# A change to a kernel

A Trainium2 kernel in raw Bass. Each change is traced through the code before it is run; then its result is given, and at the end why.

## The inputs

From the reference program:

~~~python
D_MODEL = 1024
BATCH = 1
SEQ = 256
DEPTH = 1
N_MEM = 256
D_LRU = D_MODEL // 2
LRU_BLOCKS = 8
LRU_BLOCK_DIM = D_LRU // LRU_BLOCKS
CONV_WIDTH = 4
LRU_C = 8.0
D_ATTN = D_MODEL - D_LRU
ATTN_HEADS = 8
ATTN_HEAD_DIM = D_ATTN // ATTN_HEADS
MOBA_BLOCK = 256
MOBA_TOPK = 3
MOBA_Q_CHUNK = 16
D_IN = 2 * D_LRU + 3 * D_ATTN
CROSS_HEADS = 4
CROSS_HEAD_DIM = D_MODEL // CROSS_HEADS
PEER_KEYS = 128
PEER_EXPERTS = PEER_KEYS * PEER_KEYS
PEER_HEADS = 8
PEER_TOPK = 16
PEER_QDIM = 256
PEER_HALF = PEER_QDIM // 2
PEER_TOKEN_CHUNK = 128
PEER_V_SCALE = 0.5
EPS = 1e-6
NEG = -1e30
kernel_name = "hymba_rglru_moba_peer_block"
_drawn_inputs = setup_inputs
def setup_inputs(seed: int = 0) -> dict:
    key = jax.random.key(seed)
    ks = jax.random.split(key, 32)
    def normal(k, shape, scale):
        return jax.random.normal(k, shape, jnp.float32) * scale
    def gain(k, shape):
        return 1.0 + normal(k, shape, 0.02)
    L = DEPTH
    u_a = jax.random.uniform(ks[8], (L, D_LRU), jnp.float32, minval=0.9, maxval=0.999)
    p_a = u_a ** (1.0 / LRU_C)
    lru_lambda = jnp.log(p_a) - jnp.log1p(-p_a)
    return {
        "x": normal(ks[0], (BATCH, SEQ, D_MODEL), 1.0),
        "mem": normal(ks[1], (BATCH, N_MEM, D_MODEL), 1.0),
        "ln_mix_g": gain(ks[2], (L, D_MODEL)),
        "w_in": normal(ks[3], (L, D_MODEL, D_IN), D_MODEL ** -0.5),
        "conv_w": normal(ks[4], (L, CONV_WIDTH, D_LRU), CONV_WIDTH ** -0.5),
        "conv_b": normal(ks[5], (L, D_LRU), 0.01),
        "lru_wa": normal(ks[6], (L, LRU_BLOCKS, LRU_BLOCK_DIM, LRU_BLOCK_DIM), LRU_BLOCK_DIM ** -0.5),
        "lru_ba": normal(ks[7], (L, D_LRU), 0.01),
        "lru_wx": normal(ks[9], (L, LRU_BLOCKS, LRU_BLOCK_DIM, LRU_BLOCK_DIM), LRU_BLOCK_DIM ** -0.5),
        "lru_bx": normal(ks[10], (L, D_LRU), 0.01),
        "lru_lambda": lru_lambda,
        "gn_lru_g": gain(ks[11], (L, D_LRU)),
        "gn_attn_g": gain(ks[12], (L, D_ATTN)),
        "w_out": normal(ks[13], (L, D_MODEL, D_MODEL), D_MODEL ** -0.5),
        "ln_cross_g": gain(ks[14], (L, D_MODEL)),
        "ln_mem_g": gain(ks[15], (L, D_MODEL)),
        "w_cq": normal(ks[16], (L, D_MODEL, D_MODEL), D_MODEL ** -0.5),
        "w_ck": normal(ks[17], (L, D_MODEL, D_MODEL), D_MODEL ** -0.5),
        "w_cv": normal(ks[18], (L, D_MODEL, D_MODEL), D_MODEL ** -0.5),
        "w_co": normal(ks[19], (L, D_MODEL, D_MODEL), D_MODEL ** -0.5),
        "ln_ffn_g": gain(ks[20], (L, D_MODEL)),
        "peer_wq": normal(ks[21], (L, D_MODEL, PEER_HEADS * PEER_QDIM), D_MODEL ** -0.5),
        "peer_subkeys": normal(ks[22], (L, PEER_HEADS, 2, PEER_KEYS, PEER_HALF), PEER_HALF ** -0.5),
        "peer_u": normal(ks[23], (L, PEER_EXPERTS, D_MODEL), D_MODEL ** -0.5),
        "peer_v": normal(ks[24], (L, PEER_EXPERTS, D_MODEL), PEER_V_SCALE),
        "ln_final_g": gain(ks[25], (D_MODEL,)),
    }
def setup_inputs(seed=0):
    import zlib
    import numpy as np
    out = dict(_drawn_inputs(seed))
    spreads = {}
    factors = {'lru_ba': 8.0,
     'lru_bx': 6.934,
     'gn_lru_g': 2.789,
     'ln_cross_g': 7.406,
     'ln_mem_g': 6.05,
     'ln_final_g': 7.841,
     'ln_ffn_g': 8.0}
    for name, (base, spread) in spreads.items():
        noise = np.random.default_rng([zlib.crc32(name.encode()), seed]).standard_normal(out[name].shape)
        drawn = base * np.exp(spread * noise) if base else spread * noise
        out[name] = __import__('jax').numpy.asarray(drawn.astype(out[name].dtype))
    for name, factor in factors.items():
        out[name] = (out[name] * factor).astype(out[name].dtype)
    return out
~~~

## The kernel

This version passes the check below. Parts that the changes do not touch are left out, as marked.

~~~python
from contextlib import ExitStack
import concourse.bass as bass
from concourse import mybir
F32 = mybir.dt.float32
F32R = mybir.dt.float32r
U32 = mybir.dt.uint32
ALU = mybir.AluOpType
ACT = mybir.ActivationFunctionType
X = mybir.AxisListType.X
XY = mybir.AxisListType.XY
ds = bass.ds
P = 128
T, D = 256, 1024
TT, DC = T // P, D // P
LC = 4
HEADS, DH = 8, 64
CHEADS, CDH = 4, 256
PH, TOPK, KEYS = 8, 16, 128
CONV = 4
EPS = 1e-6
NEG = -1e30
LOWEST = -3.0e38
# ... lines 23 to 29 stand in the diff
NPAR = _at
UNITS = ([("w_in", WCOL * i, "cols") for i in range(8)] + [("w_in", WCOL * i, "rows") for i in range(8, 10)]
         + [("w_ck", WCOL * i, "cols") for i in range(4)] + [("w_cv", WCOL * i, "rows") for i in range(3)]
# ... lines 33 to 37 left out
WRAW = 4
POOL_LOW = (U_CQ, U_PQ)
# ... lines 40 to 48 stand in the diff
SETS = ((0, 0, 64, 8), (0, 64, 64, 8), (1, 0, 32, 4), (1, 32, 32, 4))
BATCHES = ((0, 0, 1), (0, 1, 3), (0, 3, 5), (0, 5, PH), (1, 0, PH))
EARLY = 2
PARTS0 = 14
# ... lines 53 to 59 stand in the diff
        def at(name, off, shape, dt=F32):
            return nc.alloc_sbuf_tensor_at(name, [P] + shape, dt, offset=base + off)
# ... lines 62 to 94 stand in the diff
        eq = at("eq", m, [2, TOPK, TOPK])
        rwork = at("rwork", m + 2 * K, [P])
        topv = at("topv", m + 2 * K + 512, [3, TOPK])
        topi = at("topi", m + 2 * K + 704, [3, TOPK], U32)
        posu = at("posu", m + 2 * K + 896, [2, TOPK], U32)
        dest = at("dest", m + 3 * K + 512, [PH * TOPK])
# ... lines 101 to 103 left out
        tcol = at("tcol", m, [8]); m += 32
# ... lines 105 to 113 left out
        xs = at("xs", 88 * K, [TT, D])
# ... lines 115 to 129 left out
        bank = [ctx.enter_context(nc.psum_tensor(f"bank{i}", [P, 512], F32)) for i in range(4, 8)]
        acc = ctx.enter_context(nc.psum_tensor("acc", [P, 4, 512], F32))
        SS, RS = 0, 16
        ND = 32
        SP = 48
# ... lines 135 to 144 stand in the diff
        s_sq, s_var, s_std, s_t0, s_res, s_xs, s_tr, s_th, s_tl = (sem(n) for n in (
            "s_squares", "s_variance", "s_deviation", "s_tile0_mm", "s_residual", "s_scaled", "s_transposed", "s_t_high", "s_t_low"))
        s_rcp = sem("s_reciprocal")
        s_pool, s_dve = sem("s_pool_chain"), sem("s_dve_chain")
        s_spe, s_spc = sem("s_softplus_exp"), sem("s_softplus_done")
        s_cv, s_lg, s_sg, s_at, s_b2, s_sqr, s_y = (sem(n) for n in (
# ... lines 151 to 158 left out
        s_sca = [sem(f"s_scattered{i}") for i in range(len(SETS))]
        s_kt, s_kte = sem("s_key_cols_mm"), sem("s_key_cols")
        s_oi, s_ojq, s_oja, s_gm, s_gw, s_fx = (sem(n) for n in (
            "s_onehot_i", "s_sq_distance", "s_onehot_j", "s_route_mm", "s_route_placed", "s_late_gelu_used"))
        s_wb = [sem(f"s_wmap{i}") for i in range(2)]
# ... lines 164 to 172 stand in the diff
        def rows(ap):
            return ap.rearrange("(t p) d -> p t d", p=P)
        wd = {n: a.rearrange("(c p) n -> p c n", p=P) for n, a in w.items()}
        vd = v.rearrange("(i q j) d -> q i j d", i=KEYS, j=2)
# ... lines 177 to 199 left out
        def eslot(k, part, second):
            return (hl[:, 0], hl[:, 1], hl2, hl3v if second else hl3u)[k][:, part]
        wz = wmap.rearrange("(p a n) o -> p a (n o)", p=P, n=512)
        wm = wmap.rearrange("(i j t) o -> i j (t o)", i=KEYS, t=WT)
# ... lines 204 to 210 stand in the diff
        @block.sync
        def _(sp):
            for t in range(TT):
                sp.dma_start(xr[:, t], x[P * t:P * t + P, :]).then_inc(s_x[t], 16)
            sp.dma_start(pars[:], par).then_inc(s_par, 16)
            sp.dma_start(wraw[:, 0, 0:4], wd["w_in"][:, 0:4, 0:WCOL]).then_inc(s_w0, 16)
            sp.dma_start(wraw[:, 0, 4:8], wd["w_in"][:, 4:8, 0:WCOL]).then_inc(s_wr[0], 16)
            def unit(u):
# ... lines 219 to 221 left out
                sp.dma_start(wraw[:, u % WRAW], wd[name][:, :, c0:c0 + WCOL]).then_inc(s_wr[u % WRAW], 16)
            unit(1)
# ... lines 224 to 230 stand in the diff
                    sp.dma_start(bd[q, k, :, q], src[half::2].rearrange("m d e -> d m e")).then_inc(s_bd, 16)
            for u in range(WRAW, NU):
                unit(u)
                if u % 2 == 0 and u // 2 - U_CK // 2 in range(NZERO):
                    z = (u - U_CK) // 2
                    n = KEYS * WT // 512 // NZERO
                    sp.dma_start(wz[:, z * n:z * n + n], zeros[:].unsqueeze(1).broadcast_to([P, n, 512])).then_inc(s_zero, 16)
                if u == U_CO + 1:
                    sp.dma_start(keys[:], keys_t).then_inc(s_keys, 16)
# ... lines 240 to 273 stand in the diff
            nc.gpsimd.memset(zeros[:], 0.0).then_inc(s_const, 1)
            nc.gpsimd.memset(ident[:], 0.0).then_inc(s_pool, 1)
# ... lines 276 to 281 left out
            nc.gpsimd.affine_select(out=mask[:, P:3 * P], in_=mask[:, P:3 * P], compare_op=ALU.is_ge, fill=NEG, base=P,
                                    pattern=[[-1, 2 * P]], channel_multiplier=1).then_inc(s_const, 1)
            nc.gpsimd.iota(iota[:], pattern=[[1, P]], base=0, channel_multiplier=0,
                           allow_small_or_imprecise_dtypes=True).then_inc(s_const, 1)
            nc.gpsimd.memset(ones[:], 1.0).then_inc(s_const, 1)
# ... lines 287 to 292 stand in the diff
            pool.wait_ge(s_gss, 1)
            add(r_[:, 0], r_[:, 1]).then_inc(s_gad, 1)
            add(r_[:, 2], r_[:, 3]).then_inc(s_gad, 1)
            pool.wait_ge(s_gad, 2)
            add(r_[:, 0], r_[:, 2]).then_inc(s_gad, 1)
# ... lines 298 to 306 left out
            for b, (t, h0, h1) in enumerate(BATCHES):
                pool.wait_ge(s_gr, b + 1)
                for h in range(h0, h1):
                    for k in (2 * t, 2 * t + 1):
                        nr = SETS[k][3]
                        if h:
                            pool.wait_ge(s_sca[k], 16 * nr * h)
                        for r in range(nr):
                            nc.gpsimd.indirect_dma_start(
                                out=wmap, out_offset=bass.IndirectOffsetOnAxis(ap=set_ranks(widx, k)[:, h, r:r + 1], axis=0),
                                in_=set_ranks(gate, k)[:, h, r:r + 1], in_offset=None, compute_op=ALU.add).then_inc(s_sca[k], 16)
# ... lines 318 to 332 stand in the diff
                act.wait_ge(s_wr[u % WRAW], 16 * (u // WRAW + 1))
                if u >= 2:
                    act.wait_ge(s_wmm, u - 1)
                nc.scalar.activation(wsp[:, u % 2, 0], wraw[:, u % WRAW], ACT.Copy).then_inc(s_wh, 1)
# ... lines 337 to 341 left out
            def take_out(u):
                act.wait_ge(s_wmm, u + 1)
                dst = unit_dst(u)
# ... lines 345 to 353 left out
            def squares(n, t, src, junk):
                nc.scalar.activation(junk[:, t], src[:, t], ACT.Square,
                                     accum_out=stat[:, SS + 2 * n + t:SS + 2 * n + t + 1]).then_inc(s_sq, 1)
            def split0(c0, c1):
                return nc.scalar.activation(wsp[:, 0, 0, c0:c1], wraw[:, 0, c0:c1], ACT.Copy)
            def t_high(k, gain, dst):
                for c in range(DC):
                    if c % 2 == 0:
                        act.wait_ge(s_tr, 4 * k + c // 2 + 1)
                    nc.scalar.activation(dst[:, c, 0], bank[c // 2][:, T * (c % 2):T * (c % 2) + T], ACT.Copy,
                                         scale=pcol(gain, c)).then_inc(s_th, 1)
# ... lines 365 to 386 left out
            act.wait_ge(s_par, 16)
            t_high(0, "ln_mix", xt)
            w_high(1)
            act.wait_ge(s_mem, 16)
# ... lines 391 to 397 stand in the diff
            for mch in range(LC):
                nc.scalar.activation(cv_[:, mch], cx[:, mch, 0:T], ACT.Identity, scale=pcol("conv_w", mch),
                                     bias=pcol("conv_b", mch)).then_inc(s_cv, 1)
# ... lines 401 to 530 left out
            def split_high(k, landed, free, ready, second=False):
                if landed is not None:
                    act.wait_ge(s_raw[k], landed)
                if free is not None:
                    act.wait_ge(*free)
# ... lines 536 to 548 stand in the diff
                    act.wait_ge(s_gm, g - 1)
                for k in range(GRP):
                    last = nc.scalar.activation(oh_j[:, slot, k], iota[:], ACT.Square, scale=-1.0,
                                                bias=kt3[:, 1, t0 + k:t0 + k + 1])
# ... lines 553 to 555 left out
            for u in range(U_PQ, NU):
# ... lines 557 to 563 left out
                if u > U_PQ + 5:
# ... lines 565 to 575 stand in the diff
                landed = 16 * ((j + 4) // 4 + 1)
                if j < KEYS - 4:
# ... lines 578 to 580 left out
                if exps < len(BATCHES) and j == batch_key(exps) + 2:
                    gate_exp(exps)
# ... lines 583 to 613 stand in the diff
            chain = [0]
            def link(ins):
                chain[0] += 1
                ins.then_inc(s_dve, 1)
                dve.wait_ge(s_dve, chain[0])
# ... lines 619 to 664 left out
                    V.scalar_tensor_tensor(cv_[:, mch], cx[:, mch, s:s + T], pcol("conv_w", LC * s + mch), cv_[:, mch],
                                           ALU.mult, ALU.add).then_inc(s_cv, 1)
# ... lines 667 to 812 left out
            def split_low(k, ready, have, second=False):
                dve.wait_ge(*have)
                V.tensor_tensor(eslot(k, 1, second), raw[:, k // 2, k % 2], eslot(k, 0, second).bitcast(F32),
                                ALU.subtract).then_inc(ready, 1)
# ... lines 817 to 829 left out
            def route_part(n, part):
# ... lines 831 to 840 left out
                else:
                    V.tensor_scalar(posu[:, 0], topi[:, 2], 4, None, ALU.logical_shift_right)
                    link(V.tensor_scalar(posu[:, 1], topi[:, 2], 15, None, ALU.bitwise_and))
                    link(V.tensor_tensor(eq[:].rearrange("p a k b -> p (a k) b"),
                                         flat(posu[:]).unsqueeze(2).broadcast_to([P, 2 * TOPK, TOPK]),
                                         iota[:, 0:TOPK].unsqueeze(1).broadcast_to([P, 2 * TOPK, TOPK]), ALU.is_equal))
                    link(V.tensor_tensor(eq[:], eq[:], topi[:, 0:2].unsqueeze(2).broadcast_to([P, 2, TOPK, TOPK]), ALU.mult))
# ... lines 848 to 857 stand in the diff
                to = dest[:, ks].rearrange("p (h k) -> p h k", k=TOPK)
                gs = stat[:, GS:GS + n]
# ... lines 860 to 865 stand in the diff
                        p, src, rs = slice(nt * r, nt * r + nt), slice(t0, t0 + nt), slice(nr * r, nr * r + nr)
                        V.tensor_copy(set_ranks(gate, k)[p, h0:h1], ex[src, :, rs])
                        last = V.tensor_copy(set_ranks(widx, k)[p, h0:h1], to[src, :, rs])
                last.then_inc(s_gr, 1)
            def onehots_i(g):
                t0, slot = group_token(g) - HT, g % 2
# ... lines 872 to 878 left out
            def place(g):
                dve.wait_ge(s_gm, g + 1)
                j0, c = ROUTE0 + 2 * g, P + group_token(g)
                dve.wait_ge(s_ua, j0)
                w = bank[2 + g % 2][:].rearrange("p (t j) -> p j t", t=GRP)
                aw = act_w[:, :, c:c + GRP]
                V.tensor_copy(aw[:, j0:KEYS], w[:, j0:KEYS])
                V.tensor_tensor(aw[:, 0:j0], w[:, 0:j0], aw[:, 0:j0], ALU.mult).then_inc(s_gw, 1)
            def late_gelu(j):
# ... lines 888 to 897 stand in the diff
                    gates(0)
# ... lines 899 to 904 left out
            for k in (1, 2, 3):
                split_low(k, s_ul, (s_uh, k + 1))
# ... lines 907 to 916 stand in the diff
                    split_low_halves(j % 4, s_ul, (s_uh, j + 5))
                elif j < KEYS - 4:
# ... lines 919 to 931 left out
                if j == ROUTE0 - 2:
                    dve.wait_ge(s_kte, 1)
# ... lines 934 to 955 stand in the diff
                for t in range(TT):
# ... lines 957 to 962 left out
            def unit(u, xin, fresh=None, part=(0, DC)):
# ... lines 964 to 969 left out
                kind = UNITS[u][2]
                wh, wl = wsp[:, u % 2, 0], wsp[:, u % 2, 1]
                for k in range(2):
                    q = slice(P * k, P * k + P)
                    groups = ((0, LC), (LC, DC)) if kind == "groups" else ((0, DC),)
                    for g, (c0, c1) in enumerate(groups):
                        dst = acc[:, 2 * (u % 2) + k, WCOL * g:WCOL * g + WCOL]
# ... lines 977 to 1006 left out
            def head_pv(h):
# ... lines 1008 to 1010 left out
                    pe.wait_ge(s_pve, h)
# ... lines 1012 to 1018 stand in the diff
            transposes(1, mr)
            unit(2, xt)
            unit(3, xt)
            pe.wait_ge(s_bd, 64)
            pe.wait_ge(s_cv, CONV * LC)
# ... lines 1024 to 1115 left out
            def key_scores(h):
# ... lines 1117 to 1119 left out
                for t in range(TT):
                    for a in range(2):
                        c = T * t + KEYS * a
# ... lines 1123 to 1141 stand in the diff
                for c in range(DC):
                    pe.matmul(dst, uh[:, c], xt[:, c, 0], start=(c == 0), stop=False)
# ... lines 1144 to 1155 left out
            def route(g):
                slot = g % 2
# ... lines 1158 to 1164 left out
            for j in range(WEAVE, KEYS):
# ... lines 1166 to 1168 left out
                if j == WEAVE:
                    pe.wait_ge(s_gr, len(BATCHES))
                    pe.wait_ge(s_ua, WEAVE)
                    for k in range(3):
                        last = pe.transpose(bank[2][:, P * k:P * k + P], krow[:, 1, k], ident[:])
# ... lines 1174 to 1201 stand in the diff
    from concourse.bass_utils import run_bass_kernel_spmd as run
    def chunks(a, n):
        return np.asarray(a).reshape(-1, n, P).transpose(2, 0, 1).reshape(P, -1)
# ... lines 1205 to 1211 stand in the diff
    arrays = {
# ... lines 1213 to 1226 stand in the diff
~~~

## The check

Each version is built for the chip and then run in the instruction-level simulator with its race detector on. The run must end, and the outputs must be finite and agree with the reference within bounds. A version can fail by a data race, a semaphore race, a deadlock, NaN or inf, wrong values, a read of memory that it has not written, or a refusal by the build. The simulator fills memory that was never written with NaN and refuses most reads of bytes that still belong to an earlier tile.

## Change 1, to the kernel above

~~~diff
--- before.py
+++ after.py
@@ -23,7 +23,7 @@
 WCOL = 256
 PAR = {}
 _at = 0
-for _name, _n in (("ln_mix", DC), ("ln_mem", DC), ("ln_cross", DC), ("ln_ffn", DC), ("gn_lru", LC), ("gn_attn", LC),
+for _name, _n in (("ln_mix", DC), ("ln_mem", DC), ("ln_cross", DC), ("ln_ffn", DC), ("gn_lru", LC), ("gn_attn", LC), ("ln_final", DC),
                   ("conv_w", CONV * LC), ("conv_b", LC), ("ba", LC), ("bx", LC), ("lam", LC)):
     PAR[_name] = (_at, _n)
     _at += _n
@@ -40,9 +40,14 @@
 ACT_SCALED = ((2, 1), (3, 0))
 DVE_EVAC = set(range(U_OUT, U_CV3)) | set(range(U_CO, U_PQ))
 GRP = 4
-HT = P // 2
-NGRP = HT // GRP
+NS = 32
+DT = T - NS
+HT = P - 2 * NS
+OT = 32
+NGRP = OT // GRP
 WT = P + HT
+NSD = NS * PH * TOPK // P
+FMA0, NVG = 34, 3
 NZERO = 6
 WBK = 2
 NWB = KEYS // WBK
@@ -53,7 +58,7 @@
 HALVES = 72
 WEAVE = 92
 ROUTE0 = 95
-def build(nc, x, mem, par, wa, wx, w, keys_t, u_t, v, g_final, wmap, out):
+def build(nc, x, mem, par, wa, wx, w, keys_t, u_t, v, wmap, adump, xres, out):
     ctx = ExitStack()
     with ctx:
         base = 16512
@@ -62,33 +67,45 @@
         def sem(name):
             return ctx.enter_context(nc.semaphore(name))
         K = 1024
-        act_w = at("act_w", 0, [KEYS, T])
+        act_s = at("act_s", 0, [KEYS, NS])
+        act_w = at("act_w", 16 * K, [KEYS, DT])
+        vg = at("vg", 0, [NVG, D])
+        acc_s = at("acc_s", 12 * K, [D])
+        fin = at("fin", 16 * K, [DC, T])
+        ysq = at("ysq", 24 * K, [DC, T])
+        rst = at("rst", 32 * K, [T])
         xr = at("xr", 128 * K, [TT, D])
         xt = at("xt", 136 * K, [DC, 2, T], F32R)
         raw = at("raw", 152 * K, [2, 2, D])
         hl = at("hl", 168 * K, [2, 2, D], F32R)
         hl2 = at("hl2", 128 * K, [2, D], F32R)
         hl3v = at("hl3v", 136 * K, [2, D], F32R)
-        gfin = at("gfin", 146 * K, [D])
-        fin = at("fin", 96 * K, [TT, D])
+        xr2 = at("xr2", 144 * K, [TT, D])
         m = 184 * K
         ident = at("ident", m, [P]); m += 512
         iota = at("iota", m, [P]); m += 512
-        pars = at("pars", m, [NPAR]); m += 288
+        pars = at("pars", m, [NPAR]); m += 320
         ones = at("ones", m, [8]); m += 32
         stat = at("stat", m, [112]); m += 448
         oh_at = m
         hl3u = at("hl3u", m, [2, D], F32R)
+        whl2 = at("whl2", m, [4, 2, DT], F32R)
         m += 8 * K
-        whl = at("whl", m, [4, 2, T], F32R)
+        whl = at("whl", m, [4, 2, DT], F32R)
         mask = at("mask", m, [3 * P])
         krow = at("krow", m, [TT, 3, P])
         zeros = at("zeros", m + 4 * K, [512])
         oh_i = at("oh_i", m, [2, GRP, P])
         oh_j = at("oh_j", m + 4 * K, [2, GRP, P])
         m += 8 * K
-        kt3 = at("kt3", m, [3, HT])
-        late = at("late", m + 768, [2, HT])
+        kt3 = at("kt3", m, [3, OT])
+        gate_s = at("gate_s", m + 384, [NSD])
+        idx_v = at("idx_v", m + 512, [NSD], U32)
+        idx_a = at("idx_a", m + 640, [NSD], U32)
+        late = at("late", m + 768, [2, OT])
+        aw_s = at("aw_s", m + 1024, [NSD])
+        w_s = at("w_s", m + 1152, [NSD])
+        sel = at("sel", m + 4352, [NS])
         wblk = at("wblk", m + 1280, [2, WBK, WT])
         cand = at("cand", m, [256])
         candw = at("candw", m + K, [256])
@@ -135,10 +152,10 @@
         QS = 96
         WARM = 104
         GS = 72
-        s_par, s_mem, s_bd, s_keys, s_gf, s_out = (sem(n) for n in (
-            "s_par", "s_mem", "s_bd", "s_keys", "s_gf", "s_out"))
+        s_par, s_mem, s_bd, s_keys, s_xd, s_xr2, s_out = (sem(n) for n in (
+            "s_par", "s_mem", "s_bd", "s_keys", "s_residual_stored", "s_residual_back", "s_out"))
         s_x = [sem(f"s_x{i}") for i in range(TT)]
-        s_w0, s_w0h, s_w0l, s_warm, s_yt = (sem(n) for n in ("s_w0_first", "s_w0_first_high", "s_w0_first_low", "s_warm", "s_y_tile0"))
+        s_w0, s_w0h, s_w0l, s_warm, s_yc = (sem(n) for n in ("s_w0_first", "s_w0_first_high", "s_w0_first_low", "s_warm", "s_y_chunk"))
         s_wr = [sem(f"s_wraw{i}") for i in range(WRAW)]
         s_wh, s_wl, s_wlp, s_wmm, s_weva, s_wevd = (sem(n) for n in ("s_w_high", "s_w_low", "s_w_low_pool", "s_w_mm", "s_w_evac_act", "s_w_evac_dve"))
         s_const = sem("s_const")
@@ -164,9 +181,12 @@
         s_A = sem("s_weighed")
         s_raw = [sem(f"s_raw{i}") for i in range(4)]
         s_uh, s_ul, s_um, s_ua = (sem(n) for n in ("s_u_high", "s_u_low", "s_u_mm", "s_u_gelu"))
-        s_seed = sem("s_seed")
+        s_ad, s_ag, s_ws, s_fma, s_sum = (sem(n) for n in (
+            "s_act_dumped", "s_act_gathered", "s_sparse_weights", "s_sparse_fma", "s_sparse_sums"))
+        s_vg = [sem(f"s_v_rows{i}") for i in range(NVG)]
+        s_one, s_ysp = sem("s_ones_square"), sem("s_y_sparse")
         s_vh, s_vl, s_Wh, s_Wl, s_vm = (sem(n) for n in ("s_v_high", "s_v_low", "s_a_high", "s_a_low", "s_v_mm"))
-        s_fs, s_fv, s_fd, s_fin = (sem(n) for n in ("s_fin_squares", "s_fin_var", "s_fin_dev", "s_fin"))
+        s_ya, s_fs, s_ss, s_fd, s_fin = (sem(n) for n in ("s_y_added", "s_fin_squares", "s_fin_sums", "s_fin_dev", "s_fin"))
         def pcol(name, c, n=1):
             o = PAR[name][0] + c
             return pars[:, o:o + n]
@@ -204,7 +224,14 @@
         def ubank(j):
             return bank[j % 4] if j < WEAVE else bank[j % 2]
         def group_token(g):
-            return P - GRP * (g + 1)
+            return HT + OT - GRP * (g + 1)
+        def wslots(p):
+            return (whl if p % 4 < 2 else whl2)[:, 2 * (p % 2):2 * (p % 2) + 2]
+        def fma_step(c):
+            return FMA0 + c * (KEYS - 4 - FMA0) // NSD
+        ones_sq = iota
+        def vbank(c):
+            return acc[:, c] if c < 4 else bank[c - 4]
         def placed(j):
             return GRP * max(0, min(NGRP, (j - ROUTE0) // 2 + 1))
         block = ctx.enter_context(nc.Block())
@@ -224,7 +251,7 @@
             sp.dma_start(mr[:], rows(mem)).then_inc(s_mem, 16)
             for u in range(2, WRAW):
                 unit(u)
-            sp.wait_ge(s_const, 10)
+            sp.wait_ge(s_const, 11)
             for k, src in enumerate((wa, wx)):
                 for half in range(2):
                     q = slice(64 * half, 64 * half + 64)
@@ -240,34 +267,43 @@
             sp.wait_ge(s_pv, 8 + 4)
             for k in range(4):
                 sp.dma_start(raw[:, k // 2, k % 2], u_t[k // 2][:, k % 2]).then_inc(s_raw[k], 16)
-            with sp.Fori(1, KEYS // 4) as it:
-                for k in range(4):
-                    sp.wait_ge(s_ul, it * 4 - 4 + (k + 1))
-                    sp.dma_start(raw[:, k // 2, k % 2],
-                                 u_t[ds(it * 2 + k // 2, 1)].rearrange("o p j d -> (o p) j d")[:, k % 2]).then_inc(s_raw[k], 16)
+            sp.wait_ge(s_res, 2 * TT)
+            sp.dma_start(rows(xres), xr[:]).then_inc(s_xd, 16)
+            ad = adump.rearrange("(i j t) o -> i j (t o)", i=KEYS, t=NS)
+            def dump(j0, j1):
+                sp.wait_ge(s_ua, j1)
+                sp.dma_start(ad[:, j0:j1], act_s[:, j0:j1]).then_inc(s_ad, 16)
+            for j in range(4, KEYS):
+                sp.wait_ge(s_ul, j - 3)
+                sp.dma_start(raw[:, j // 2 % 2, j % 2], u_t[j // 2][:, j % 2]).then_inc(s_raw[j % 4], 16)
+                if j in (40, 72, 104):
+                    dump(j - 40, j - 8)
+                if j == 126:
+                    dump(96, 120)
             for k in range(4):
                 sp.wait_ge(s_ul, KEYS - 4 + k + 1)
                 sp.dma_start(raw[:, k // 2, k % 2], vd[k // 2][:, k % 2]).then_inc(s_raw[k], 16)
             sp.wait_ge(s_rt, TT * PH)
             for k, (_, _, _, nr) in enumerate(SETS):
                 sp.wait_ge(s_sca[k], 16 * nr * PH)
-            for q in range(2):
-                sp.dma_start(wblk[:, q], wm[:, WBK * q:WBK * q + WBK]).then_inc(s_wb[q], 16)
+            def weights(p):
+                if p >= 2:
+                    sp.wait_ge(s_A, p - 1)
+                sp.dma_start(wblk[:, p % 2], wm[:, WBK * p:WBK * p + WBK]).then_inc(s_wb[p % 2], 16)
+            for p in range(4):
+                weights(p)
+            dump(120, KEYS)
             sp.wait_ge(s_um, KEYS)
-            sp.dma_start(gfin[:], g_final.rearrange("(o d) -> o d", o=1).broadcast_to([P, D])).then_inc(s_gf, 16)
-            with sp.Fori(1, KEYS // 4) as it:
-                for q in range(2):
-                    for k in (2 * q, 2 * q + 1):
-                        sp.wait_ge(s_vl, it * 4 - 4 + (k + 1))
-                        sp.dma_start(raw[:, q, k % 2],
-                                     vd[ds(it * 2 + q, 1)].rearrange("o i j d -> (o i) j d")[:, k % 2]).then_inc(s_raw[k], 16)
-                    sp.wait_ge(s_A, it * 2 + q - 1)
-                    sp.dma_start(wblk[:, q], wm[:, ds(it * (2 * WBK) + WBK * q, WBK)]).then_inc(s_wb[q], 16)
-            for t in range(TT):
-                for n in range(2):
-                    sp.wait_ge(s_fin, 2 * t + n + 1)
-                    sp.dma_start(out[P * t:P * t + P, 512 * n:512 * n + 512], fin[:, t, 512 * n:512 * n + 512]).then_inc(s_out, 16)
-            sp.wait_ge(s_out, 2 * 16 * TT)
+            sp.dma_start(xr2[:], rows(xres)).then_inc(s_xr2, 16)
+            for j in range(4, KEYS):
+                sp.wait_ge(s_vl, j - 3)
+                sp.dma_start(raw[:, j // 2 % 2, j % 2], vd[j // 2][:, j % 2]).then_inc(s_raw[j % 4], 16)
+                if j % 2 and (j + 3) // 2 < NWB:
+                    weights((j + 3) // 2)
+            for c in range(DC):
+                sp.wait_ge(s_fin, c + 1)
+                sp.dma_start(out[P * c:P * c + P, :], fin[:, c]).then_inc(s_out, 16)
+            sp.wait_ge(s_out, 16 * DC)
         @block.gpsimd
         def _(pool):
             nc.gpsimd.memset(bd[:].rearrange("p a b c -> p (a b c)"), 0.0).then_inc(s_const, 1)
@@ -287,6 +323,7 @@
             for t in range(TT):
                 nc.gpsimd.iota(tcol[:, t:t + 1], pattern=[[1, 1]], base=P * t, channel_multiplier=1,
                                allow_small_or_imprecise_dtypes=True).then_inc(s_const, 1)
+            nc.gpsimd.memset(tcol[:, 3:4], EPS).then_inc(s_const, 1)
             nc.gpsimd.memset(cx[:, :, 0:CONV - 1], 0.0).then_inc(s_const, 1)
             def add(dst, src):
                 return nc.gpsimd.tensor_tensor(dst, dst, src, ALU.add)
@@ -318,15 +355,21 @@
             def weigh(b, q):
                 aw = act_w[:, ds(b * WBK, WBK), 0:WT]
                 nc.gpsimd.tensor_tensor(aw, aw, wblk[:, q], ALU.mult).then_inc(s_A, 1)
-            for b in range(2):
-                pool.wait_ge(s_ua, WBK * b + WBK)
-                pool.wait_ge(s_wb[b], 16)
-                weigh(b, b)
-            pool.wait_ge(s_ua, KEYS)
-            with pool.Fori(1, NWB // 2) as it:
-                for q in range(2):
-                    pool.wait_ge(s_wb[q], it * 16 + 16)
-                    weigh(it * 2 + q, q)
+            for p in range(4):
+                pool.wait_ge(s_ua, WBK * p + WBK)
+                pool.wait_ge(s_wb[p % 2], 16 * (p // 2 + 1))
+                weigh(p, p % 2)
+            pool.wait_ge(s_gm, NGRP)
+            nc.gpsimd.memset(ones_sq[:], 1.0).then_inc(s_one, 1)
+            pool.wait_ge(s_ad, 16 * 5)
+            for c in range(NSD):
+                nc.gpsimd.indirect_dma_start(out=aw_s[:, c:c + 1], out_offset=None, in_=adump,
+                                             in_offset=bass.IndirectOffsetOnAxis(ap=idx_a[:, c:c + 1], axis=0)).then_inc(s_ag, 16)
+            for c in range(NSD):
+                if c >= NVG:
+                    pool.wait_ge(s_fma, c - NVG + 1)
+                nc.gpsimd.indirect_dma_start(out=vg[:, c % NVG], out_offset=None, in_=v,
+                                             in_offset=bass.IndirectOffsetOnAxis(ap=idx_v[:, c:c + 1], axis=0)).then_inc(s_vg[c % NVG], 16)
         @block.scalar
         def _(act):
             def w_high(u):
@@ -391,7 +434,7 @@
             for t in range(TT):
                 squares(1, t, mr, kct[:].rearrange("p (t c) n -> p t (c n)", t=TT))
                 tile_deviation(1, t)
-            act.wait_ge(s_const, 10)
+            act.wait_ge(s_const, 11)
             for u in (0, 1):
                 unit(u)
             act.wait_ge(s_weva, 2)
@@ -536,13 +579,13 @@
                 nc.scalar.activation(eslot(k, 0, second), raw[:, k // 2, k % 2], ACT.Copy).then_inc(ready, 1)
             def gelu(j):
                 act.wait_ge(s_um, j + 1)
-                aw, n = act_w[:, ds(j, 1)].rearrange("p o t -> p (o t)"), placed(j)
-                last = nc.scalar.activation(aw[:, 0:T - n], ubank(j)[:, 0:T - n], ACT.Gelu)
+                n = placed(j)
+                nc.scalar.activation(act_w[:, j, 0:DT - n], ubank(j)[:, 0:DT - n], ACT.Gelu)
                 if n:
                     if j >= ROUTE0 + 2:
                         act.wait_ge(s_fx, j - ROUTE0 - 1)
-                    last = nc.scalar.activation(late[:, j % 2, 0:n], ubank(j)[:, T - n:T], ACT.Gelu)
-                last.then_inc(s_ua, 1)
+                    nc.scalar.activation(late[:, j % 2, 0:n], ubank(j)[:, DT - n:DT], ACT.Gelu)
+                nc.scalar.activation(act_s[:, j], ubank(j)[:, DT:T], ACT.Gelu).then_inc(s_ua, 1)
             def onehots_j(g):
                 t0, slot = group_token(g) - HT, g % 2
                 if g >= 2:
@@ -565,11 +608,12 @@
                     split_high(u - U_PQ - 6, 16, None, s_uh)
             key_rows(PH - 1)
             for k in (2, 3):
-                split_high(k, 16, (s_seed, 1) if k == 2 else None, s_uh)
+                split_high(k, 16, (s_xd, 16) if k == 2 else None, s_uh)
             gate_exp(1)
             act.wait_ge(s_zero, 16 * NZERO)
-            def a_high(j, slot):
-                nc.scalar.activation(whl[:, slot, 0], act_w[:, ds(j, 1)].rearrange("p o t -> p (o t)"), ACT.Copy).then_inc(s_Wh, 1)
+            def a_high(p):
+                act.wait_ge(s_A, p + 1)
+                nc.scalar.activation(wslots(p)[:, :, 0], act_w[:, 2 * p:2 * p + 2], ACT.Copy).then_inc(s_Wh, 1)
             exps = EARLY
             for j in range(KEYS):
                 gelu(j)
@@ -583,31 +627,33 @@
                     exps += 1
                 if j == WEAVE:
                     act.wait_ge(s_kt, 1)
-                    nc.scalar.activation(kt3[:], bank[2][:, 0:3 * P].rearrange("p (a t) -> p a t", a=3)[:, :, HT:P], ACT.Copy).then_inc(s_kte, 1)
+                    nc.scalar.activation(kt3[:], bank[2][:, 0:3 * P].rearrange("p (a t) -> p a t", a=3)[:, :, HT:HT + OT], ACT.Copy).then_inc(s_kte, 1)
                     act.wait_ge(s_kte, 1)
                 if j + 2 in range(ROUTE0, ROUTE0 + 2 * NGRP, 2):
                     onehots_j((j + 2 - ROUTE0) // 2)
                 if j == KEYS - 2:
                     act.wait_ge(s_gw, NGRP)
-                    for k in range(4):
-                        if k % WBK == 0:
-                            act.wait_ge(s_A, k // WBK + 1)
-                        a_high(k, k)
+                    for p in range(2):
+                        a_high(p)
             split_high(3, 16 * (KEYS // 4 + 1), (s_um, KEYS), s_vh, second=True)
+            for p in (2, 3):
+                a_high(p)
             act.wait_ge(s_fx, KEYS - ROUTE0)
-            with act.Fori(0, KEYS // 4 - 1) as it:
-                for k in range(4):
-                    split_high(k, (it + 2) * 16 + 16 * (KEYS // 4), (s_vm, it * 4 + (k + 1)), s_vh, second=True)
-                    if k % WBK == 0:
-                        act.wait_ge(s_A, it * (4 // WBK) + (4 // WBK + k // WBK + 1))
-                    a_high(it * 4 + (k + 4), k)
+            for j in range(KEYS - 4):
+                split_high(j % 4, 16 * (KEYS // 4 + (j + 4) // 4 + 1), (s_vm, j + 1), s_vh, second=True)
+                if j % 2 and (j + 7) // 2 < NWB:
+                    a_high((j + 7) // 2)
             warm_sqrt()
-            for t in range(TT):
-                act.wait_ge(*((s_yt, 1) if t == 0 else (s_vm, KEYS)))
-                nc.scalar.activation(xs[:, t].rearrange("p (a n) -> p a n", a=2), acc[:, 2 * t:2 * t + 2, :], ACT.Square,
-                                     accum_out=stat[:, SS + t:SS + t + 1]).then_inc(s_fs, 1)
-                act.wait_ge(s_fv, t + 1)
-                nc.scalar.activation(stat[:, RS + t:RS + t + 1], stat[:, SS + t:SS + t + 1], ACT.Sqrt).then_inc(s_fd, 1)
+            act.wait_ge(s_vm, KEYS - 2)
+            act.wait_ge(s_sum, 1)
+            act.wait_ge(s_Wl, NWB)
+            for c in range(DC):
+                nc.scalar.activation(fin[:, c], vbank(c)[:, DT:T + DT], ACT.Copy).then_inc(s_ysp, 1)
+            for c in range(DC):
+                act.wait_ge(s_ya, c + 1)
+                nc.scalar.activation(ysq[:, c], fin[:, c], ACT.Square).then_inc(s_fs, 1)
+            act.wait_ge(s_ss, 1)
+            nc.scalar.activation(rst[:], acc[:, 0, 0:T], ACT.Sqrt, bias=tcol[:, 3:4], scale=1.0 / D).then_inc(s_fd, 1)
         @block.vector
         def _(dve):
             V = nc.vector
@@ -848,10 +894,18 @@
                     ks = slice(TOPK * h, TOPK * h + TOPK)
                     link(V.tensor_reduce(krow[:, t, 0:2, ks], eq[:], X, ALU.add))
                     V.tensor_scalar(krow[:, t, 2, ks], topv[:, 2], topv[:, 2, 0:1], None, ALU.subtract).then_inc(s_rt, 1)
+            def sparse_rows(dst, src):
+                nr = NSD // PH
+                to, fr = (a.rearrange("p (h k) -> p h k", h=PH) for a in (dst[:], src[:]))
+                for r in range(TOPK // nr):
+                    last = V.tensor_copy(to[NS * r:NS * r + NS], fr[P - NS:P, :, nr * r:nr * r + nr])
+                link(last)
             def gates(b):
                 t, h0, h1 = BATCHES[b]
                 n, ks = h1 - h0, slice(TOPK * h0, TOPK * h1)
                 link(V.scalar_tensor_tensor(dest[:, ks], krow[:, t, 0, ks], float(KEYS), krow[:, t, 1, ks], ALU.mult, ALU.add))
+                if t == 1:
+                    sparse_rows(idx_v, dest)
                 link(V.tensor_scalar(dest[:, ks], dest[:, ks], float(WT), tcol[:, t:t + 1], ALU.mult, ALU.add))
                 dve.wait_ge(s_ge, b + 1)
                 ex = krow[:, t, 2, ks].rearrange("p (h k) -> p h k", k=TOPK)
@@ -860,6 +914,9 @@
                 link(V.tensor_reduce(gs, ex, X, ALU.add))
                 link(V.reciprocal(gs, gs))
                 link(V.tensor_tensor(ex, ex, gs.unsqueeze(2).broadcast_to([P, n, TOPK]), ALU.mult))
+                if t == 1:
+                    sparse_rows(gate_s, krow[:, t, 2])
+                    link(V.tensor_scalar(idx_a[:], idx_v[:], float(NS), tcol[:, 2:3], ALU.mult, ALU.add))
                 for k in (2 * t, 2 * t + 1):
                     _, t0, nt, nr = SETS[k]
                     for r in range(TOPK // nr):
@@ -888,10 +945,15 @@
                 n = placed(j)
                 dve.wait_ge(s_gw, n // GRP)
                 dve.wait_ge(s_ua, j + 1)
-                V.tensor_tensor(act_w[:, j, T - n:T], act_w[:, j, T - n:T], late[:, j % 2, 0:n], ALU.mult).then_inc(s_fx, 1)
+                V.tensor_tensor(act_w[:, j, DT - n:DT], act_w[:, j, DT - n:DT], late[:, j % 2, 0:n], ALU.mult).then_inc(s_fx, 1)
             def route_parts(p0, p1):
                 for p in range(p0, p1):
                     route_part(p // 4, p % 4)
+            for r in range(P // NS):
+                q = slice(NS * r, NS * r + NS)
+                last = V.tensor_scalar(tcol[q, 2:3], tcol[q, 0:1], float(-NS * r), None, ALU.add)
+            link(last)
+            V.tensor_scalar(sel[:], iota[:, 0:NS], tcol[:, 2:3], None, ALU.is_equal)
             for u in range(U_PQ, NU - 2):
                 unit(u)
                 if u == U_PQ + 4:
@@ -907,10 +969,25 @@
             route_parts(12, PARTS0)
             gates(1)
             dve.wait_ge(s_zero, 16 * NZERO)
-            def a_low(j, slot):
-                dve.wait_ge(s_Wh, j + 1)
-                V.tensor_tensor(whl[:, slot, 1], act_w[:, ds(j, 1)].rearrange("p o t -> p (o t)"), whl[:, slot, 0].bitcast(F32),
-                                ALU.subtract).then_inc(s_Wl, 1)
+            def a_low(p):
+                dve.wait_ge(s_Wh, p + 1)
+                V.tensor_tensor(wslots(p)[:, :, 1], act_w[:, 2 * p:2 * p + 2], wslots(p)[:, :, 0].bitcast(F32), ALU.subtract).then_inc(s_Wl, 1)
+            def weigh(p):
+                dve.wait_ge(s_wb[p % 2], 16 * (p // 2 + 1))
+                aw = act_w[:, 2 * p:2 * p + 2, 0:WT]
+                V.tensor_tensor(aw, aw, wblk[:, p % 2], ALU.mult).then_inc(s_A, 1)
+            def sparse_fma(c):
+                if c == 0:
+                    dve.wait_ge(s_ag, 16 * NSD)
+                    V.tensor_tensor(w_s[:], gate_s[:], aw_s[:], ALU.mult).then_inc(s_ws, 1)
+                    dve.wait_ge(s_ws, 1)
+                dve.wait_ge(s_vg[c % NVG], 16 * (c // NVG + 1))
+                w = w_s[:, c:c + 1]
+                if c:
+                    dve.wait_ge(s_fma, c)
+                    V.scalar_tensor_tensor(acc_s[:], vg[:, c % NVG], w, acc_s[:], ALU.mult, ALU.add).then_inc(s_fma, 1)
+                else:
+                    V.tensor_scalar(acc_s[:], vg[:, 0], w, None, ALU.mult).then_inc(s_fma, 1)
             parts, batches = PARTS0, EARLY
             for j in range(KEYS):
                 if HALVES <= j < KEYS - 4:
@@ -934,22 +1011,29 @@
                 if j + 2 in range(ROUTE0, ROUTE0 + 2 * NGRP, 2):
                     onehots_i((j + 2 - ROUTE0) // 2)
                 if j == KEYS - 2:
-                    for k in range(4):
-                        a_low(k, k)
+                    for p in range(2):
+                        a_low(p)
             split_low(3, s_vl, (s_vh, 4), second=True)
-            with dve.Fori(0, KEYS // 4 - 1) as it:
-                for k in range(4):
-                    split_low(k, s_vl, (s_vh, it * 4 + (k + 5)), second=True)
-                    a_low(it * 4 + (k + 4), k)
-            dve.wait_ge(s_gf, 16)
-            for t in range(TT):
-                dve.wait_ge(s_fs, t + 1)
-                V.tensor_scalar(stat[:, SS + t:SS + t + 1], stat[:, SS + t:SS + t + 1], 1.0 / D, EPS, ALU.mult, ALU.add).then_inc(s_fv, 1)
-                dve.wait_ge(s_fd, t + 1)
-                link(V.reciprocal(stat[:, RS + t:RS + t + 1], stat[:, RS + t:RS + t + 1]))
-                for n in range(2):
-                    V.scalar_tensor_tensor(fin[:, t, 512 * n:512 * n + 512], acc[:, 2 * t + n, :], stat[:, RS + t:RS + t + 1],
-                                           gfin[:, 512 * n:512 * n + 512], ALU.mult, ALU.mult).then_inc(s_fin, 1)
+            for p in (2, 3):
+                a_low(p)
+            c = 0
+            for j in range(KEYS - 4):
+                if j % 2 and (j + 7) // 2 < NWB:
+                    weigh((j + 7) // 2)
+                split_low(j % 4, s_vl, (s_vh, j + 5), second=True)
+                if j % 2 == 0 and 4 <= (j + 6) // 2 < NWB:
+                    a_low((j + 6) // 2)
+                if c < NSD and j == fma_step(c):
+                    sparse_fma(c)
+                    c += 1
+            for c in range(DC):
+                dve.wait_ge(s_ysp, c + 1)
+                dve.wait_ge(s_yc, c + 1)
+                V.tensor_tensor(fin[:, c, NS:T], vbank(c)[:, 0:DT], fin[:, c, NS:T], ALU.add).then_inc(s_ya, 1)
+            dve.wait_ge(s_fd, 1)
+            link(V.reciprocal(rst[:], rst[:]))
+            for c in range(DC):
+                V.scalar_tensor_tensor(fin[:, c], fin[:, c], pcol("ln_final", c), rst[:], ALU.mult, ALU.mult).then_inc(s_fin, 1)
         @block.tensor
         def _(pe):
             def transposes(n, src):
@@ -1012,7 +1096,7 @@
                 vh = slice(DH * h, DH * h + DH)
                 pe.matmul(bank[OUB][half, 0:T], v_sb[:, 0, vh], ptr[:, h % 2, 0:T], start=True, stop=False)
                 pe.matmul(bank[OUB][half, P:T], v_sb[:, 1, vh], ptr[:, h % 2, T:T + P], start=False, stop=True).then_inc(s_pv, 1)
-            pe.wait_ge(s_const, 10)
+            pe.wait_ge(s_const, 11)
             transposes(0, xs)
             unit(0, xt, (s_tl, 0))
             unit(1, xt)
@@ -1123,19 +1207,12 @@
                         last = pe.matmul(bank[h % 4][:, c:c + KEYS], qpt[:, 2 * h + a, P * t:P * t + P], keys[:, 2 * h + a],
                                          start=True, stop=True)
                 last.then_inc(s_ks, 1)
-            def seed(t):
-                for n in range(2):
-                    last = pe.matmul(acc[:, 2 * t + n], ident[:], xr[:, t, 512 * n:512 * n + 512], start=True, stop=False,
-                                     skip_group_check=True)
-                return last
             for u in range(U_PQ + 1, NU):
                 unit(u, xt)
                 if u < NU - 1:
                     key_scores(u - U_PQ - 1)
             key_scores(PH - 2)
-            seed(0)
             key_scores(PH - 1)
-            seed(1).then_inc(s_seed, 1)
             def u_key(slot, dst):
                 uh = eslot(slot, 0, False).rearrange("p (c i) -> p c i", c=DC)
                 ul = eslot(slot, 1, False).rearrange("p (c i) -> p c i", c=DC)
@@ -1174,28 +1251,59 @@
                     last.then_inc(s_kt, 1)
                 if j in range(ROUTE0, ROUTE0 + 2 * NGRP, 2):
                     route((j - ROUTE0) // 2)
-            def v_wait(j):
+            def v_key(k, first=False, narrow=False, final=False):
+                vh, vl = eslot(k % 4, 0, True), eslot(k % 4, 1, True)
+                whole = (whl if k % 8 < 4 else whl2)[:, k % 4]
+                for c in range(DC):
+                    if first and c == 4:
+                        pe.wait_ge(s_ua, KEYS)
+                        pe.wait_ge(s_gw, NGRP)
+                    q = slice(P * c, P * c + P)
+                    both = vbank(c).rearrange("p (a t) -> p a t", a=2)[:, :, 0:DT]
+                    if narrow:
+                        pe.matmul(both[:, 0], vh[:, q], whole[:, 0], start=False, stop=False, skip_group_check=True)
+                        pe.matmul(both[:, 0], vh[:, q], whole[:, 1], start=False, stop=False, skip_group_check=True)
+                    else:
+                        pe.matmul(both, vh[:, q], whole, start=first, stop=False, skip_group_check=True)
+                    last = pe.matmul(both[:, 0], vl[:, q], whole[:, 0], start=False, stop=final, skip_group_check=True)
+                    if final:
+                        last.then_inc(s_yc, 1)
+                return last
+            def seed():
+                pe.wait_ge(s_xr2, 16)
+                for c in range(DC):
+                    for t in range(TT):
+                        pe.matmul(vbank(c)[:, P * t:P * t + P], xr2[:, t, P * c:P * c + P], ident[:], start=False, stop=False,
+                                  skip_group_check=True)
+            def sparse_sums():
+                pe.wait_ge(s_fma, NSD)
+                for c in range(DC):
+                    last = pe.matmul(vbank(c)[:, DT:T], acc_s[:, P * c:P * c + P], sel[:], start=False, stop=False,
+                                     skip_group_check=True)
+                last.then_inc(s_sum, 1)
+            for j in range(8):
                 pe.wait_ge(s_vl, j + 1)
-                pe.wait_ge(s_Wl, j + 1)
-            def v_tile(slot, t, last_key=False):
-                vh, vl = eslot(slot, 0, True), eslot(slot, 1, True)
-                ah, al = whl[:, slot, 0, P * t:P * t + P], whl[:, slot, 1, P * t:P * t + P]
-                for k, (a, b) in enumerate(((ah, vh), (ah, vl), (al, vh))):
-                    for n in range(2):
-                        last = pe.matmul(acc[:, 2 * t + n], a, b[:, 512 * n:512 * n + 512], start=False,
-                                         stop=last_key and k == 2, skip_group_check=True)
-                return last
-            with pe.Fori(0, KEYS // 4 - 1) as it:
-                for slot in range(4):
-                    v_wait(it * 4 + slot)
-                    v_tile(slot, 0)
-                    v_tile(slot, 1).then_inc(s_vm, 1)
-            for slot in range(4):
-                v_wait(KEYS - 4 + slot)
-                last = v_tile(slot, 0, slot == 3)
-            last.then_inc(s_yt, 1)
-            for slot in range(4):
-                v_tile(slot, 1, slot == 3).then_inc(s_vm, 1)
+                pe.wait_ge(s_Wl, j // 2 + 1)
+                v_key(j, first=j == 0).then_inc(s_vm, 1)
+            seed()
+            with pe.Fori(1, KEYS // 8 - 1) as it:
+                for k in range(8):
+                    pe.wait_ge(s_vl, it * 8 + (k + 1))
+                    pe.wait_ge(s_Wl, it * 4 + (k // 2 + 1))
+                    v_key(k).then_inc(s_vm, 1)
+            for j in range(KEYS - 8, KEYS):
+                if j == KEYS - 2:
+                    sparse_sums()
+                pe.wait_ge(s_vl, j + 1)
+                pe.wait_ge(s_Wl, j // 2 + 1)
+                last = v_key(j, narrow=j >= KEYS - 2, final=j == KEYS - 1)
+                if j < KEYS - 1:
+                    last.then_inc(s_vm, 1)
+            pe.wait_ge(s_one, 1)
+            for c in range(DC):
+                pe.wait_ge(s_fs, c + 1)
+                last = pe.matmul(acc[:, 0, 0:T], ones_sq[:], ysq[:, c], start=c == 0, stop=c == DC - 1, skip_group_check=True)
+            last.then_inc(s_ss, 1)
 def kernel(**inputs):
     import numpy as np
     import concourse.bacc as bacc
@@ -1205,7 +1313,7 @@
     i = {k: np.asarray(a) for k, a in inputs.items()}
     par = np.concatenate([
         chunks(i["ln_mix_g"][0], DC), chunks(i["ln_mem_g"][0], DC), chunks(i["ln_cross_g"][0], DC), chunks(i["ln_ffn_g"][0], DC),
-        chunks(i["gn_lru_g"][0], LC), chunks(i["gn_attn_g"][0], LC), chunks(i["conv_w"][0], LC), chunks(i["conv_b"][0], LC),
+        chunks(i["gn_lru_g"][0], LC), chunks(i["gn_attn_g"][0], LC), chunks(i["ln_final_g"], DC), chunks(i["conv_w"][0], LC), chunks(i["conv_b"][0], LC),
         chunks(i["lru_ba"][0], LC), chunks(i["lru_bx"][0], LC), chunks(i["lru_lambda"][0], LC)], axis=1)
     u_t = i["peer_u"][0].reshape(KEYS, KEYS // 2, 2, DC, P).transpose(1, 4, 2, 3, 0).reshape(KEYS // 2, P, 2, D)
     keys_t = i["peer_subkeys"][0].reshape(2 * PH, KEYS, P).transpose(2, 0, 1)
@@ -1213,14 +1321,15 @@
         "x": i["x"][0], "mem": i["mem"][0], "par": par, "wa": i["lru_wa"][0], "wx": i["lru_wx"][0],
         "w_in": i["w_in"][0], "w_ck": i["w_ck"][0], "w_cv": i["w_cv"][0], "w_out": i["w_out"][0], "w_cq": i["w_cq"][0],
         "w_co": i["w_co"][0], "w_pq": i["peer_wq"][0], "keys_t": keys_t, "u_t": u_t, "v": i["peer_v"][0],
-        "g_final": i["ln_final_g"],
     }
     arrays = {k: np.ascontiguousarray(a) for k, a in arrays.items()}
     nc = bacc.Bacc("TRN2", target_bir_lowering=False, num_devices=1)
     ap = {k: nc.dram_tensor(k, a.shape, mybir.dt.from_np(a.dtype), kind="ExternalInput").ap() for k, a in arrays.items()}
     wmap = nc.dram_tensor("wmap", (KEYS * KEYS * WT, 1), F32, kind="Internal").ap()
-    out = nc.dram_tensor("out", (T, D), F32, kind="ExternalOutput").ap()
+    adump = nc.dram_tensor("adump", (KEYS * KEYS * NS, 1), F32, kind="Internal").ap()
+    xres = nc.dram_tensor("xres", (T, D), F32, kind="Internal").ap()
+    out = nc.dram_tensor("out", (D, T), F32, kind="ExternalOutput").ap()
     w = {k: ap[k] for k in ("w_in", "w_ck", "w_cv", "w_out", "w_cq", "w_co", "w_pq")}
-    build(nc, ap["x"], ap["mem"], ap["par"], ap["wa"], ap["wx"], w, ap["keys_t"], ap["u_t"], ap["v"], ap["g_final"], wmap, out)
+    build(nc, ap["x"], ap["mem"], ap["par"], ap["wa"], ap["wx"], w, ap["keys_t"], ap["u_t"], ap["v"], wmap, adump, xres, out)
     r = run(nc, [arrays], core_ids=[0])
-    return r.results[0]["out"].reshape(1, T, D)
+    return np.roll(r.results[0]["out"].reshape(D, T), -NS, axis=1).T.reshape(1, T, D)
~~~

### Trace

1. Hunks in order.
- `PAR` gains `ln_final`; NPAR 64 to 72, `pars` room 320 B.
- NS=32, DT=224, HT=64 (unchanged), OT=32, NGRP=8, WT=192 (unchanged), NSD=32, FMA0=34, NVG=3.
- `build` drops `g_final`, gains `adump`, `xres`.
- SBUF: `act_s` 0–16K, `act_w` 16–128K, `vg` 0–12K, `acc_s` 12–16K, `fin` 16K, `ysq` 24K, `rst` 32K, `xr2` 144–152K, `whl2` on `hl3u`; `kt3`, `late` shrink; `gate_s`, `idx_v`, `idx_a`, `aw_s`, `w_s`, `sel` share the region with `cand`, `eq`, `dest`, `wblk`.
- Semaphores renamed and added.
- Helpers `group_token`, `wslots`, `fma_step`, `vbank`, `ones_sq = iota`.
- `s_const` waits 10 to 11 on SP, ACT, PE; Pool gains one memset.
- SP: store of `xr`, unrolled u loop with `dump`, `weights`, reload `xr2`, chunked output.
- Pool: `weigh` for p 0..3, memset of `ones_sq`, gathers.
- ACT: `gelu` split three ways, `s_seed` replaced by `s_xd`, paired `a_high`, new tail.
- DVE: `sparse_rows`, `idx_a`, `tcol[:, 2]`, `sel`, `weigh`, `sparse_fma`, new tail.
- PE: old `seed` removed; `v_key`, `seed`, `sparse_sums`, sum of squares.
- Host: transposed output, rolled by -NS.

2. Layout. Call the region at `kt3` R. The printed `eq` is at `m`, the same R as `cand`, since `cand` and `candw` precede it with no step in `m`. Byte ranges: `kt3` 0–384, `gate_s` 384–512, `idx_v` 512–640, `idx_a` 640–768, `late` 768–1024, `aw_s` 1024–1152, `w_s` 1152–1280, `wblk` 1280–4352 (2·2·192·4 = 3072), `sel` 4352–4480. `eq` covers 0–2048, `topv`/`topi`/`posu` 2560–3072, `dest` 3584–4096. The size added to `m` after R is left out (lines 101–103). `pars` grows everything by 32 B only.

3. Do `gate_s`, `idx_v`, `idx_a` survive `cand` and `eq`? They are written in `gates(b)` with t == 1, which is only batch 4, `(1, 0, PH)`, the last. That batch needs all 8 heads of tile 1 routed, and batches 0–3 cover tile 0. So the routing writes to `eq` lie earlier on the same DVE queue, chained by `link`. `kt3` is written at WEAVE behind `s_kt`, which follows `pe.wait_ge(s_gr, len(BATCHES))`; it ends at 384, short of `gate_s`. No overwrite arises.

4. `s_const`. Printed increments: `bd`, `zeros`, `mask`, `iota`, `ones`, `tcol` ×2, new memset, `cx`: nine, with two more in left-out lines matching the old 10. All waits ask for the full 11. The new DVE lines read `tcol[q, 0:1]` and `iota`, written by Pool; earlier DVE waits on PE results carry PE's wait on 11.

5. `dump` against `gelu`. `dump(0, 32)` at j=40 waits `s_ua >= 32`; then (32,64), (64,96), (96,120), (120,128): five DMAs, 80, and Pool waits `16 * 5`, the full count. Is the wait at j=40 reachable? Raw slots up to 40 are loaded, so PE can run keys to 36. `s_ua` rides on the last activation, the `act_s` write; ScalarE queues are strict FIFO per the Trainium skill, "PSUM — Partial Sum Buffer". `vg` overwrites `act_s` only after `s_ad` reaches 80. Closed by `pool.wait_ge(s_ad, 16 * 5)`.

6. `s_A` has two incrementers. Pool gives 1..4, DVE 5..64. DVE's first `weigh(4)` (j=1) follows `a_low(3)`, which waits `s_Wh >= 4`, behind `a_high(3)`'s `s_A >= 4`. So the increments are ordered. `weights(p)` waits `s_A >= p - 1`: p=2 after weigh 0, freeing slot 0. SP order: j=5 issues `weights(4)` after `s_vl >= 2`; j=7 issues `weights(5)` after `s_vl >= 4`. DVE at j=1 waits `weights(4)` with `s_vl` at 5. At DVE j=3, `weigh(5)` needs SP j=7: available. Last: SP j=123 gives p=63, needing `s_vl >= 120`; DVE j=119 has `s_vl` at 123. No cycle.

7. Slot reuse of `whl`/`whl2`. `a_high(4)` at ACT j=1 overwrites keys 0,1's slots; `split_high` at j=1 waited `s_vm >= 2`. `a_high(63)` at j=119 replaces keys 118,119, waited `s_vm >= 120`. `whl2` lies on `hl3u`; `a_high(2)` follows the wait `(s_um, KEYS)`. `whl` lies on `oh_i`/`oh_j`, guarded by `s_gw >= NGRP`. DVE `a_low(4)` at j=2 needs ACT j=1, which needs raw key 5 from SP j=5: satisfied.

8. PSUM accumulation. `both` is [P,2,224] at columns 0–224 and 256–480; `start=first` clears the bank's bits. `seed` writes columns 0–128 and 128–256: 0–224 accumulate, 224–256 have clear bits and are overwritten with tokens 224–255's residual. `sparse_sums` adds onto 224–256. Banks 4–7 are guarded at `c == 4` by `s_ua` and `s_gw`. The previous readers of `acc` are evacuations that precede the key loop through `s_uh`/`s_ul`. The `narrow` keys 126,127 write only 0–224.

9. Tail copy. ACT reads `vbank(c)[:, DT:T + DT]`, columns 224–480, after `s_vm >= KEYS - 2` (126, keys 0..125 done) and `s_sum >= 1`. PE, right after `sparse_sums()`, runs `v_key(126, narrow=True)` and `v_key(127)` writing columns 0–224 of the same eight banks, all 128 partitions. PE's waits there are `s_vl >= 127` and `s_Wl >= 64`, both from DVE. Do they place PE after ACT's copies? `s_ysp` is waited on only by DVE in its tail, after those increments. Do ACT's waits place it after keys 126,127? No: 126 excludes them, and key 127 increments `s_yc`, which ACT never waits on before the copies. So TensorE writes and ScalarE reads of one bank × quadrant are unordered. The bytes are disjoint, but the Trainium skill, "PSUM — Partial Sum Buffer", states that two engines on one bank × quadrant collide even at disjoint columns. ACT's last wait, `s_Wl >= 64`, is the same one PE needs, so both start together. This is a PSUM bank conflict on every schedule.

10. Remaining tail. DVE's add on `vbank(c)[:, 0:DT]` waits `s_ysp` and `s_yc` per chunk; PE has then left bank c. The ones matmul into `acc[:, 0]` follows `s_fs >= 1`, hence `s_ya >= 1`. `fin` overlays `act_w` keys 0–9, free after `s_Wl >= NWB`. `fin` holds [sparse 32, dense 224]; the roll by -32 restores token order. `ones_sq` memset on `iota` follows `s_gm >= NGRP`, after the one-hot readers.

11. Sparse path. `fma_step(c)` runs 34 to 34 + 31·90//32 = 121, distinct values under 124, so all 32 run. `s_vg` has one semaphore per slot; reuse waits `s_fma >= c - 2`. `idx_a = idx_v*32 + token` matches `(i j t)` with t=32. `sel` at 4352 may overlap left-out tensors; those lines are not printed. `xr` is overwritten as `hl2` only after `s_xd`; `xr2` lands on `xt` after `s_um >= KEYS`.

12. Weighing. Counts, slots and the accumulation close. The one fault the printed lines show is step 9: ScalarE reads of the eight banks unordered against TensorE writes for keys 126 and 127. The forecast is a data race by PSUM bank conflict; a pass remains possible only if the detector compares bytes rather than banks.

Verdict before the run: it fails with a data race (chance of passing: 36 in 100).

### Result

The version failed with a data race.

~~~text
PsumBankConflict: PSUM bank conflict (core 0): Activation READ(acc) and the earlier PE WRITE(acc) both use PSUM bank 4, partitions 0-31, and nothing orders them: the earlier instruction is PE instruction #7186 and engine Activation is only synchronized with PE instructions through #7183.
Prior Instruction I-9933 :  PE Matmult out=[dt.float32@acc_set:[[2048, 128], [1, 224]]] in=[dt.float32r@whl2_69_set+896:[[1792, 128], [1, 224]], dt.float32r@hl2_60_set+1024:[[2048, 128], [1, 128]]] start_tensor_calc=False stop_tensor_calc=False tile_size=(128, 128) tile_position=(0, 0) 
Current Instruction I-3642 : ACT Activation wait:S[s_a_low]>=64 out=[dt.float32@fin_53_set:[[2048, 128], [1, 256]]] in=[dt.float32@acc_set+224:[[2048, 128], [1, 256]], 0, 1, 0] func=ActivationFunctionType.Copy  update:S[s_y_sparse]++1
~~~

## Trying a fix

Step 9 already found this fault. Bank 4 is `acc[:, 0]`: the ACT copy into `fin` after `s_a_low` >= 64 is ordered only through PE #7183, while PE #7186, the `vl` matmul of key 126, writes that bank. The copy needs chunk c's final matmul, counted by `s_yc`.

~~~diff
--- before.py
+++ after.py
@@ -649,4 +649,5 @@
             act.wait_ge(s_Wl, NWB)
             for c in range(DC):
+                act.wait_ge(s_yc, c + 1)
                 nc.scalar.activation(fin[:, c], vbank(c)[:, DT:T + DT], ACT.Copy).then_inc(s_ysp, 1)
             for c in range(DC):
~~~

`s_yc` reaches c + 1 on the last write of key 127 to bank c, so each copy follows every PE write there. The next PE write to `acc[:, 0]` waits for `s_fs`, after all copies and the DVE add. No wait of keys 126 and 127 depends on `s_ysp`, so no cycle arises, and `s_yc` keeps its eight ordered increments. What remains is a second fault hidden until now, in the tail or in the sparse values, whose left-out neighbours cannot be read. Chance of passing: 87 in 100.

The patched version passed the check.

The run confirms that the `s_yc` wait closes the conflict and that the forecast's hidden second fault did not show; the patched version was not run on a chip. The patch cures the fault. Each copy now follows key 127's last matmul into its own bank, so no copy can overlap key 126, while a copy can still overlap key 127's matmuls into later banks. The `s_vm` and `s_sum` waits before the copies are now implied.

## Why change 1 failed

The rule that decides is the one in the Trainium skill, "PSUM — Partial Sum Buffer": two engines on one bank × quadrant at once collide even at disjoint columns, with status 1004 and mostly wrong data for the reader. A chip would be harmed whenever the two overlap in time. Before the change, ACT read the first two banks of `acc` behind `s_yt` and the other two behind `(s_vm, KEYS)`, each raised by the last matmul into those banks.

The trace in hindsight. Step 9 decided it: its finding that the matmuls and the copies are unordered holds. Its sentence that `s_Wl >= 64` makes both start together is false. DVE brings `s_Wl` to 64 at j=120, before the `s_fma` count of 32 at j=121 that `s_sum` needs, so the wait on `s_sum` already covers it. After `sparse_sums` PE also needs `s_vl >= 127`, which DVE gives at j=122 and on which the copies do not wait. Step 1 is false in "NPAR 64 to 72": the count goes from 72 to 80, matching 288 and 320 bytes. The failing result settles step 12's doubt: for two engines in PSUM the detector compares bank × quadrant, not bytes. Steps 3, 4 and 8 rested on left-out lines (the routing order, two `s_const` increments and DVE's earlier waits, the earlier readers of `acc`). Step 11 left an overlap of `sel` open; the patched version leaves `sel` where it was and passes, so the check found no harm there.

To carry over. When a change lets ScalarE or VectorE read some columns of a PSUM bank early while TensorE still has matmuls to issue into other columns of it, check per bank × quadrant that the read waits on the last matmul before it and that the next matmul waits on the read.
